# A change to a kernel

A Trainium2 kernel in raw Bass. Each change is traced through the code before it is run; then its result is given, and at the end why.

## The inputs

From the reference program:

~~~python
D_MODEL = 1024
BATCH = 1
SEQ = 256
DEPTH = 2
GRID_W = 64
CTX_LEN = 256
EPS = 1e-6
N_BRANCH = 4
BRANCH_W = 512
POOL_GROUPS = 4
POOL_GC = BRANCH_W // POOL_GROUPS
POOL_WINDOWS = (2, 4, 8, 16)
DIFF_HEADS = 4
DIFF_DH = 64
DIFF_DV = BRANCH_W // DIFF_HEADS
DIFF_QBLOCK = 128
ROPE_BASE = 10000.0
SGU_GROUPS = 4
SGU_GC = BRANCH_W // SGU_GROUPS
SGU_CHUNK = 128
NA_HEADS = 8
NA_DH = BRANCH_W // NA_HEADS
NA_WIN_R = 8
NA_WIN_C = 16
N_EXPERTS = 16
EC_CAPACITY = 2
D_EXPERT = 1024
COL_SIZES = (
    DIFF_HEADS * 2 * DIFF_DH,
    BRANCH_W,
    BRANCH_W,
    BRANCH_W,
    DIFF_HEADS * 2 * DIFF_DH,
    BRANCH_W,
    BRANCH_W,
    BRANCH_W,
    BRANCH_W,
    N_BRANCH * D_MODEL,
)
KV_COLS = sum(COL_SIZES[:4])
IN_COLS = sum(COL_SIZES)
kernel_name = "hybrid_gated_branch_dit_block"
_drawn_inputs = setup_inputs
def setup_inputs(seed: int = 0) -> dict:
    key = jax.random.key(seed)
    ks = jax.random.split(key, 24)
    nrm = lambda k, shape, s: jax.random.normal(k, shape, jnp.float32) * s
    D, L, E, F = D_MODEL, DEPTH, N_EXPERTS, D_EXPERT
    return {
        'x': nrm(ks[0], (BATCH, SEQ, D), 1.0),
        'c': nrm(ks[1], (BATCH, D), 1.0),
        'ctx': nrm(ks[2], (BATCH, CTX_LEN, D), 1.0),
        'c_ctx': nrm(ks[3], (D,), 1.0),
        'w_mod': nrm(ks[4], (L, D, 6 * D), 0.5 * D ** -0.5),
        'b_mod': nrm(ks[5], (L, 6 * D), 0.02),
        'norm1_g': 1.0 + nrm(ks[6], (L, D), 0.02),
        'norm2_g': 1.0 + nrm(ks[7], (L, D), 0.02),
        'w_in': nrm(ks[8], (L, D, IN_COLS), D ** -0.5),
        'pool_w': nrm(ks[9], (L, POOL_GROUPS, POOL_GC, POOL_GC), POOL_GC ** -0.5),
        'pool_scale': 1.0 + nrm(ks[10], (L, BRANCH_W), 0.1),
        'diff_lambda': nrm(ks[11], (L, 4, DIFF_DH), 0.1),
        'diff_subln_g': 1.0 + nrm(ks[12], (L, DIFF_DV), 0.02),
        'sgu_norm_g': 1.0 + nrm(ks[13], (L, BRANCH_W), 0.02),
        'sgu_w': nrm(ks[14], (L, SGU_GROUPS, SGU_CHUNK, SGU_CHUNK), SGU_CHUNK ** -0.5),
        'sgu_b': 1.0 + nrm(ks[15], (L, SGU_GROUPS, SGU_CHUNK), 0.1),
        'na_rpb': nrm(ks[16], (L, NA_HEADS, 2 * NA_WIN_R - 1, 2 * NA_WIN_C - 1), 0.1),
        'w_br': nrm(ks[17], (L, N_BRANCH, BRANCH_W, D), BRANCH_W ** -0.5),
        'w_out': nrm(ks[18], (L, D, D), D ** -0.5),
        'router_w': nrm(ks[19], (L, D, E), D ** -0.5),
        'moe_w1': nrm(ks[20], (L, E, D, F), D ** -0.5),
        'moe_w3': nrm(ks[21], (L, E, D, F), D ** -0.5),
        'moe_w2': nrm(ks[22], (L, E, F, D), F ** -0.5),
        'final_g': 1.0 + nrm(ks[23], (D,), 0.02),
    }
def setup_inputs(seed=0):
    import zlib
    import numpy as np
    out = dict(_drawn_inputs(seed))
    spreads = {}
    factors = {'norm1_g': 5.33,
     'norm2_g': 5.848,
     'diff_lambda': 3.451,
     'diff_subln_g': 8.0,
     'sgu_norm_g': 8.0,
     'sgu_b': 3.22,
     'na_rpb': 8.0,
     'final_g': 2.908}
    for name, (base, spread) in spreads.items():
        noise = np.random.default_rng([zlib.crc32(name.encode()), seed]).standard_normal(out[name].shape)
        drawn = base * np.exp(spread * noise) if base else spread * noise
        out[name] = __import__('jax').numpy.asarray(drawn.astype(out[name].dtype))
    for name, factor in factors.items():
        out[name] = (out[name] * factor).astype(out[name].dtype)
    return out
~~~

## The kernel

This version passes the check below. Parts that the changes do not touch are left out, as marked.

~~~python
import math
from contextlib import ExitStack
import numpy as np
import concourse.bass as bass
from concourse import mybir
D = 1024
T = 256
L = 2
GRID_W = 64
BW = 512
NBR = 4
E = 16
# ... lines 13 to 17 left out
KD = D // 128
NEG = -1.0e30
NSLOT = 6
ESLOT = 12
GROUPS = [("su", "f", 3584), ("sv", "t", 4096), ("pz", "f", 3072), ("dk", "f", 0), ("dv", "t", 512),
# ... lines 23 to 25 left out
NW = 4 * len(GROUPS)
NC_ALL = NW + NBR * KD + KD
MERGE_ORDER = (0, 2, 1, 3)
C_ID, C_FLIP, C_PERM = 0, 128, 256
C_COS, C_SIN = 384, 640
C_TRI, C_ONE = 896, 1024
C_IOTA, C_MASK = 1152, 1184
# ... lines 33 to 39 stand in the diff
S_ALL = 48
# ... lines 41 to 73 left out
        self.sem, self.per_layer = sem, per_layer
    def at(self, layer, count):
        return self.sem, sum(self.per_layer[:layer]) + count
# ... lines 77 to 88 left out
        units.append(dict(u, bank=4 + na % 4, order=na))
# ... lines 90 to 115 left out
    blocks = attention_blocks(l)
    nb = len(blocks)
# ... lines 118 to 128 left out
def mod_steps(l):
    first = [(l, q) for q in range(3 * KD, 5 * KD)] + ([(l + 1, q) for q in range(2 * KD)] if l + 1 < L else [])
    second = [(l, q) for q in range(2 * KD, 3 * KD)] + [(l, q) for q in range(5 * KD, 6 * KD)]
    return first, second
def merge_steps(l):
    first, second = mod_steps(l)
    half, slots = 2 * KD, attention_slots(l)
    steps, m = [], 0
    for n in range(NBR * KD):
# ... lines 138 to 143 left out
        u["mod"] = [(m_ + (0 if n < half else len(first)), todo[m_])
# ... lines 145 to 150 stand in the diff
    ALU = mybir.AluOpType
    AX = mybir.AxisListType
    ds = bass.ds
    ctx = ExitStack()
    with ctx:
        def sb(name, shape, dt=f32, where=ctx):
            return where.enter_context(nc.sbuf_tensor(name, shape, dt))
        def signal(name, *per_layer):
            return Signal(ctx.enter_context(nc.semaphore(name)), list(per_layer))
        def counter(name):
            return ctx.enter_context(nc.semaphore(name))
# ... lines 162 to 164 left out
        cst = sb("cst", [128, C_ALL])
        par = sb("par", [128, P_ALL])
# ... lines 167 to 169 left out
        work = sb("work", [128, 9, 512])
        small = sb("small", [128, 256])
        cond = sb("cond", [128, KD, 32])
# ... lines 173 to 179 stand in the diff
        msk = sb("msk", [128, 2, 2 * E])
        place = sb("place", [128, 2, 2, E])
        with ExitStack() as mixers:
            wr = sb("wr", [128, 2, 2, 1024], f32r, mixers)
            hTr = sb("hTr", [128, 2, KD, 2 * T], f32r, mixers)
# ... lines 185 to 187 left out
        PS = ctx.enter_context(nc.psum_tensor("PS", [128, 8, 512], f32))
        def unit_of(i, n=1):
            return arena[:, i:i + n, :].rearrange("p a b -> p (a b)")
# ... lines 191 to 193 left out
        branches = unit_of(0, 4).rearrange("p (i k t) -> p i k t", i=NBR, k=4)
        nab = nab_all[:, :].rearrange("p (h n) -> p h n", h=8)
        x_flat = x[:, :, :].rearrange("p a b -> p (a b)")
        mT = [x_flat[:, :].rearrange("p (k t) -> p k t", k=KD), x_flat[:, 2 * D:].rearrange("p (k t) -> p k t", k=KD)]
        g1b = unit_of(6).rearrange("p (a b) -> p a b", a=2)
        htmp = unit_of(6).rearrange("p (a b) -> p a b", a=4)
# ... lines 200 to 219 left out
        ss, ms, rstd = small[:, 0:4], small[:, 4:8], small[:, 8:12]
        half = small[:, 12:16]
        nmx = small[:, 16:20].rearrange("p (a b) -> p a b", a=2)
# ... lines 223 to 232 left out
        p_t = work[:, 0:4, :].rearrange("p (a b) c -> p a b c", a=2)
# ... lines 234 to 239 stand in the diff
        loaded = [counter(f"slot_loaded{i}") for i in range(NSLOT)]
# ... lines 241 to 243 left out
        x_loaded = counter("x_loaded")
# ... lines 245 to 249 left out
        MOD0 = 2 * KD
        MS = [MOD0 + sum(len(x_) for x_ in mod_steps(0)), sum(len(x_) for x_ in mod_steps(1))]
        mod_sum = signal("mod_sum", *MS)
        mod_part = signal("mod_part", *MS)
        mod_cols = signal("mod_cols", 3, 1)
        mod_ready = signal("mod_ready", 3, 1)
        NGB = [KD * streams(l) + KD for l in range(L)]
        gate_bc = signal("gate_bc", *NGB)
# ... lines 258 to 265 stand in the diff
        tmp_dve = signal("tmp_dve", *[2 * n for _, _, n in norms[:4]])
        h_hi = signal("h_hi", *[4 * n for _, _, n in norms[:4]])
        h_lo = signal("h_lo", *[4 * n for _, _, n in norms[:4]])
        w_hi = signal("w_hi", NC_ALL, NC_ALL)
        w_lo = signal("w_lo", NC_ALL, NC_ALL)
        chunk_sum = signal("chunk_sum", NC_ALL, NC_ALL)
        rw_hi = signal("rw_hi", 1, 1)
# ... lines 273 to 277 left out
        dve_step = counter("dve_step")
# ... lines 279 to 288 left out
        BL = [attention_blocks(l) for l in range(L)]
        NB = [len(b) for b in BL]
        TU = [tr_units(l) for l in range(L)]
        scores = signal("scores", *NB)
        maxes = signal("maxes", *NB)
        exps = signal("exps", *NB)
        probs = signal("probs", *NB)
        tr_made = signal("tr_made", *[len(u) for u, _ in TU])
        at_act = signal("at_act", *[n["act"] for _, n in TU])
# ... lines 298 to 304 left out
        NM = NBR * KD
        projs = signal("projs", NM, NM)
        sigs = signal("sigs", NM, NM)
        gated = signal("gated", NM, NM)
        merged = signal("merged", NM, NM)
        m_hi = signal("m_hi", KD, KD)
# ... lines 311 to 317 stand in the diff
        aff_ready = signal("aff_ready", 1, 1)
# ... lines 319 to 351 left out
        def item(kind, l, idx, release):
            item_at[kind, l, idx] = (len(items) % NSLOT, len(items) // NSLOT)
            items.append((kind, l, idx, release))
# ... lines 355 to 369 stand in the diff
                if n < MOD0:
                    return 0, n
                n -= MOD0
# ... lines 373 to 378 stand in the diff
            n = {"act": 0, "dve": 0}
# ... lines 380 to 384 left out
        def _(sync):
# ... lines 386 to 390 left out
            def load_items(lo, hi):
                for n in range(lo, hi):
# ... lines 393 to 408 left out
                    elif idx < NW + NM:
# ... lines 410 to 412 left out
                        dst = dst.rearrange("p (k n) -> p k n", k=KD)
                    else:
                        src = w_out_v[l, idx - NW - NM]
                    sync.dma_start(dst, src).then_inc(loaded[n % NSLOT], 16)
# ... lines 417 to 425 stand in the diff
                at_item = end
# ... lines 427 to 446 left out
        def _(pe):
            def mm(o, a, b, first, last):
                return nc.tensor.matmul(o, a, b, start=first, stop=last)
            def take(key):
                slot, use = item_at[key]
                pe.wait_ge(loaded[slot], 16 * (use + 1))
                return ring[:, slot, :]
            def three(o, wh, wl, ah, al, first, last, weights_move):
                if weights_move:
                    mm(o, ah, wh, first, False)
                    mm(o, ah, wl, False, False)
                    return mm(o, al, wh, False, last)
                mm(o, wh, ah, first, False)
                mm(o, wh, al, False, False)
                return mm(o, wl, ah, False, last)
# ... lines 462 to 480 left out
                        i.then_inc(mod_cols.sem, 1)
# ... lines 482 to 494 stand in the diff
                        nc.tensor.matmul(o[32 * j:32 * j + 32, :], cond[:, k, :], w[:, k * 128:(k + 1) * 128],
                                         start=(kk == 0), stop=(kk == 1 and j > 0), tile_position=(0, 32 * j),
                                         skip_group_check=True)
# ... lines 498 to 505 stand in the diff
                            for j in range(2):
                                i = nc.tensor.transpose(PS[:, 4 * s + kp, kk * T + j * 128:kk * T + (j + 1) * 128],
                                                        xn[:, 2 * s + j, (2 * kp + kk) * 128:(2 * kp + kk + 1) * 128],
                                                        ident)
                        i.then_inc(xt_ready.sem, 1)
# ... lines 511 to 525 stand in the diff
                for u in units:
# ... lines 527 to 600 left out
                def values(b):
                    kind, s, qt, h = blocks[b]
                    nkt, m0 = (4, 0) if s == 0 else (2, 2)
                    g = b // 4
                    if b % 4 == 0 and g >= 1:
                        pe.wait_ge(*o_norm.at(l, g))
                    mine = [u for u in tr if u["kind"] == "p" and u["b"] == b]
                    for u in mine:
                        pe.wait_ge(*own(u, at_act, at_dve).at(l, u["nth"]))
                    for u in mine:
                        w = 128 // len(mine)
                        c = h * 128 + u["a"] * w
                        v = region["dv"] if kind == "diff" else region["nv"]
                        for kt in range(nkt):
                            i = mm(PS[:, 4, c:c + w], at[:, u["t"] % 2, kt * 128:(kt + 1) * 128],
                                   v[:, m0 + kt, c:c + w], kt == 0, kt == nkt - 1)
                    i.then_inc(pv.sem, 1)
# ... lines 618 to 623 left out
                    i.then_inc(tr_made.sem, 1)
# ... lines 625 to 635 stand in the diff
                done = MOD0 if l == 0 else 0
                open_mod = None
# ... lines 638 to 670 stand in the diff
                for s in range(7):
                    pe.sem_inc(e_freed[s], 1)
# ... lines 673 to 687 left out
                pe.wait_ge(*mix_sum.at(l, 2 * NT[l]))
                pe.sem_inc(chunk_sum.sem, 1)
# ... lines 690 to 707 stand in the diff
                                            aff[:, j, 0:NS, :].rearrange("p a b -> p (a b)"), ident)
# ... lines 709 to 785 left out
        def _(act):
# ... lines 787 to 790 left out
            def high(l, j):
                if j >= NC_ALL:
                    return
                slot, use = item_at["chunk", l, j]
                act.wait_ge(loaded[slot], 16 * (use + 1))
# ... lines 796 to 825 stand in the diff
                tok = NS * T
                if l:
                    act.wait_ge(*comb_x.at(l - 1, 2 * NT[l - 1] * NP[l - 1]))
                squares(2 * l, 2)
                high(l, 0)
                high(l, 1)
# ... lines 832 to 838 stand in the diff
                n_aux = 0
# ... lines 840 to 918 left out
# ... lines 919 to 931 stand in the diff
                                act.wait_ge(*gate_bc.at(l, bc + 1))
                                dst = g1b[:, s, (q % KD) * 128:(q % KD + 1) * 128] if q // KD == 2 else \
# ... lines 934 to 936 left out
                for _, (ml, q) in MERGE[l][-1]["mod"]:
                    for s in range(streams(ml) if q // KD == 2 else 1):
                        act.wait_ge(*gate_bc.at(l, bc + 1))
                        dst = g1b[:, s, (q % KD) * 128:(q % KD + 1) * 128] if q // KD == 2 else \
                            g2r[:, (q % KD) * 128:(q % KD + 1) * 128]
                        nc.scalar.activation(dst, PS[:, bc % 2, 0:128], ACT.Copy).then_inc(gate_rows.sem, 1)
                        bc += 1
# ... lines 944 to 960 stand in the diff
# ... lines 961 to 978 left out
        def _(pool):
            steps = [0]
            def step(ins):
                steps[0] += 1
                ins.then_inc(pool_step, 1)
                pool.wait_ge(pool_step, steps[0])
# ... lines 985 to 993 left out
# ... lines 994 to 999 stand in the diff
            for l in range(L):
                NS = streams(l)
                tok = NS * T
# ... lines 1003 to 1010 stand in the diff
# ... lines 1011 to 1038 left out
                pool.tensor_tensor(tb, tb, cst[:, C_MASK:C_MASK + GRID_W].unsqueeze(1).broadcast_to([128, 48, GRID_W]),
                                   ALU.add).then_inc(bias_masked.sem, 1)
# ... lines 1041 to 1050 stand in the diff
            def step(ins):
                steps[0] += 1
                ins.then_inc(dve_step, 1)
                dve.wait_ge(dve_step, steps[0])
            def low(l, j):
                if j >= NC_ALL:
                    return
                slot, _ = item_at["chunk", l, j]
                dve.wait_ge(*w_hi.at(l, j + 1))
                nc.vector.tensor_tensor(wr[:, j % 2, 1, :], ring[:, slot, :], wr[:, j % 2, 0, :].bitcast(f32),
# ... lines 1061 to 1067 stand in the diff
                g0 = (S_N1 if norm == 0 else S_N2) + KD * ml
                step(nc.vector.tensor_scalar(modA[:, norm, :, :], cols[:, 1, :, :], 1.0, None, ALU.add))
# ... lines 1070 to 1114 stand in the diff
                step(nc.vector.tensor_tensor(lt, lp[:, :, 0, :], lp[:, :, 1, :], ALU.mult))
                nc.vector.reduce_sum(lam[:, 0:2], lt, axis=AX.X).then_inc(lam_prod.sem, 1)
# ... lines 1117 to 1124 left out
                for pos, u in enumerate(units):
# ... lines 1126 to 1180 left out
                    if u["kind"] == "w" and u["name"] == "pz" and u["ch"] == 3:
                        dve.wait_ge(*v_rstd.at(l, 1))
                        for m in range(2 * NS):
                            nc.vector.tensor_scalar(v_[:, m, :], v_[:, m, :], vmv[:, m, 0:1], vrstd[:, m:m + 1],
                                                    ALU.subtract, ALU.mult).then_inc(v_norm.sem, 1)
# ... lines 1186 to 1199 stand in the diff
                        nk = 2 * T if s == 0 else T
                        dve.wait_ge(*exps.at(l, b + 1))
                        if kind == "diff":
# ... lines 1203 to 1207 left out
                            nc.vector.scalar_tensor_tensor(out=p_t[:, b % 2, 0, 0:nk], in0=p_t[:, b % 2, 1, 0:nk],
                                                           scalar=r_[:, 1:2], in1=p_t[:, b % 2, 0, 0:nk],
                                                           op0=ALU.mult, op1=ALU.add).then_inc(probs.sem, 1)
# ... lines 1211 to 1216 stand in the diff
                        nkt = 4 if blocks[u["b"]][1] == 0 else 2
# ... lines 1218 to 1243 left out
                                .then_inc(o_norm.sem, 1)
# ... lines 1245 to 1294 stand in the diff
                                     negate=True).then_inc(r_max.sem, 1)
                dve.wait_ge(*r_exp.at(l, NT[l]))
                step(nc.vector.reciprocal(rinv[:, 0:NT[l]], rsum[:, 0:NT[l]]))
                for m in range(NT[l]):
                    ins = nc.vector.tensor_scalar(aff[:, m % 2, m // 2, :], rex[:, m, :], rinv[:, m:m + 1], None, ALU.mult)
# ... lines 1300 to 1377 left out
    par = np.zeros((L, 128, P_ALL), np.float32)
# ... lines 1379 to 1393 left out
    d.update(par=par, stay=stay, cst=shape_constants(), final_g=np.ascontiguousarray(wide(a["final_g"])))
# ... lines 1395 to 1406 left out
~~~

## The check

Each version is built for the chip and then run in the instruction-level simulator with its race detector on. The run must end, and the outputs must be finite and agree with the reference within bounds. A version can fail by a data race, a semaphore race, a deadlock, NaN or inf, wrong values, a read of memory that it has not written, or a refusal by the build. The simulator fills memory that was never written with NaN and refuses most reads of bytes that still belong to an earlier tile.

## Change 1, to the kernel above

~~~diff
--- before.py
+++ after.py
@@ -33,7 +33,8 @@
 C_SELC, C_SELR, C_SELY = 1248, 1250, 1506
 C_CNT = 1634
 C_ALL = C_CNT + 4 * 16
-P_POOLW, P_SGUW, P_SGUB, P_LAM, P_RW = 0, 512, 1024, 1536, 1792
+P_POOLW, P_SGUW, P_RW, P_SGUB, P_LAM = 0, 512, 1024, 1152, 1664
+RW_COLS = KD * E + 128 - E
 P_PSC, P_SUBG, P_SGUG = 1920, 1924, 1925
 P_ALL = 1929
 S_N1, S_N2, S_C = 0, 16, 32
@@ -145,6 +146,13 @@
                     for m_ in range(at_ * len(todo) // half, (at_ + 1) * len(todo) // half)]
         steps.append(u)
     return steps
+def unit_events(u):
+    events = [("gates", 0), ("gates", 1), ("proj", None)] + [("mod", m) for m in u["mod"]]
+    n, k, order = len(u["att"]), len(events), []
+    for i, e in enumerate(events):
+        order.append(e)
+        order += [("att", u["att"][j]) for j in range(n) if (j + 1) * k // n - 1 == i]
+    return order
 def build(nc, A, out):
     f32, f32r = mybir.dt.float32, mybir.dt.float32r
     ACT = mybir.ActivationFunctionType
@@ -173,7 +181,7 @@
         modp = sb("modp", [128, 2, 128])
         modA = sb("modA", [128, 2, 2, KD])
         modB = sb("modB", [128, 2, 2, KD])
-        rwr = sb("rwr", [128, 2, 128], f32r)
+        rwr = sb("rwr", [128, 2, RW_COLS], f32r)
         selp = sb("selp", [128, 256])
         rex = sb("rex", [128, 4, E])
         aff = sb("aff", [128, 2, 2, E])
@@ -234,6 +242,7 @@
         at = work[:, 4:6, :]
         on = work[:, 6, :]
         sgt = work[:, 7:9, :]
+        mix_tmp = lambda c: unit_of(7)[:, 1024 + 512 * (c % 2):1536 + 512 * (c % 2)]
         vtmp = work[:, 7:9, :]
         NT = [2 * streams(l) for l in range(L)]
         norms = [(0, 0, 2), (0, 1, streams(0)), (1, 0, 2), (1, 1, streams(1)), (2, 0, 1)]
@@ -258,8 +267,7 @@
         gate_rows = signal("gate_rows", *NGB)
         NN = [2 * n for _, _, n in norms]
         sq_done = signal("sq_done", *NN)
-        ms_done = signal("ms_done", *[1] * 5)
-        rstd_done = signal("rstd_done", *[1] * 5)
+        rstd_done = signal("rstd_done", *[n for _, _, n in norms])
         xn_ready = signal("xn_ready", *NN)
         xt_ready = signal("xt_ready", *[4 * n for _, _, n in norms[:4]])
         tmp_act = signal("tmp_act", *[2 * n for _, _, n in norms[:4]])
@@ -311,7 +319,10 @@
         m_lo = signal("m_lo", KD, KD)
         x_back = counter("x_back")
         mix_sum = signal("mix_sum", *[2 * n for n in NT])
+        mix_gated = signal("mix_gated", *[2 * n for n in NT])
         mix_x = signal("mix_x", *[2 * n for n in NT])
+        logitsT = signal("logitsT", 1, 1)
+        logits_copied = signal("logits_copied", 1, 1)
         logits = signal("logits", 1, 1)
         r_max = signal("r_max", 1, 1)
         r_exp = signal("r_exp", *NT)
@@ -355,15 +366,15 @@
         for n in range(MOD0):
             item("mod", 0, n, mod_sum.at(0, n + 1))
         for l in range(L):
-            for q in range(NW):
+            for q in range(NW + 2):
                 item("chunk", l, q, w_lo.at(l, q + 1))
             done = MOD0 if l == 0 else 0
             for u in MERGE[l]:
-                item("chunk", l, NW + u["n"], w_lo.at(l, NW + u["n"] + 1))
                 item("br", l, u["n"], projs.at(l, u["n"] + 1))
+                item("chunk", l, NW + u["n"] + 2, w_lo.at(l, NW + u["n"] + 3))
                 for m_, _ in u["mod"]:
                     item("mod", l, done + m_, mod_sum.at(l, done + m_ + 1))
-            for k in range(KD):
+            for k in range(2, KD):
                 item("chunk", l, NW + NM + k, w_lo.at(l, NW + NM + k + 1))
         def mod_of(l, n):
             if l == 0:
@@ -373,6 +384,8 @@
             first, second = mod_steps(l)
             return (first + second)[n]
         block = ctx.enter_context(nc.Block())
+        def mod_bank(l, n):
+            return 5 + n % 2 if l == 0 and n < MOD0 else 7
         def own(u, a, d):
             return a if u["by"] == "act" else d
         def last_of(units, name, kind):
@@ -417,9 +430,10 @@
             sync.dma_start(stay[:, :], A["stay"]).then_inc(consts_loaded, 16)
             sync.dma_start(cst[:, :], A["cst"]).then_inc(consts_loaded, 16)
             sync.dma_start(bm[:, :, :], A["b_mod"].rearrange("l (a b) -> a l b", b=128)).then_inc(consts_loaded, 16)
+            load_items(0, 4)
             sync.dma_start(x[:, 0:2, :], A["x"].rearrange("o (m p) d -> p (o m) d", p=128)).then_inc(x_loaded, 16)
             sync.dma_start(x[:, 2:4, :], A["ctx"].rearrange("o (m p) d -> p (o m) d", p=128)).then_inc(x_loaded, 16)
-            at_item = 0
+            at_item = 4
             for l in range(L):
                 end = max(n for n, it in enumerate(items) if it[1] == l) + 1
                 load_items(at_item, end)
@@ -482,13 +496,16 @@
             def mod_chunk(l, n):
                 ml, q = mod_of(l, n)
                 w = take(("mod", l, n))
-                if n:
+                start = l == 0 and n < MOD0
+                if start and n >= 2:
+                    pe.wait_ge(*mod_part.at(l, n - 1))
+                elif n and not start:
                     pe.wait_ge(*mod_part.at(l, n))
                 if l == 0 and n == MOD0:
                     pe.wait_ge(*mod_ready.at(0, 1))
                 if n == (MOD0 if l == 0 else 0) + len(mod_steps(l)[0]):
                     pe.wait_ge(*mod_ready.at(l, 3 if l == 0 else 1))
-                o = PS[:, 7, 0:128]
+                o = PS[:, mod_bank(l, n), 0:128]
                 for kk in range(2):
                     for j in range(4):
                         k = 4 * kk + j
@@ -498,8 +515,8 @@
                 nc.tensor.matmul(o[0:2, :], cst[0:48, C_ID + q:C_ID + q + 1].broadcast_to([48, 2]), bm[:, ml, :],
                                  start=False, stop=True, tile_position=(0, 0), skip_group_check=True)\
                     .then_inc(mod_sum.sem, 1)
-            def transposes(nn, n_streams):
-                for s in range(n_streams):
+            def transposes(nn, of_streams):
+                for s in of_streams:
                     pe.wait_ge(*xn_ready.at(nn, 2 * s + 2))
                     for kp in range(4):
                         for kk in range(2):
@@ -511,15 +528,17 @@
             pe.wait_ge(consts_loaded, 48)
             pe.wait_ge(cond_ready, 2)
             for n in range(MOD0):
+                mod_chunk(0, n)
                 if n:
                     mod_post(0, n - 1)
-                mod_chunk(0, n)
+                if n == MOD0 - 3:
+                    transposes(0, [0])
             mod_post(0, MOD0 - 1)
             pe.wait_ge(*mod_ready.at(0, 1))
             for l in range(L):
                 NS = streams(l)
                 tok = NS * T
-                transposes(2 * l, 2)
+                transposes(2 * l, [1] if l == 0 else [0, 1])
                 units, counts = WU[l]
                 pe.wait_ge(*h_lo.at(2 * l, 8))
                 seen = {"w": [], "aux": []}
@@ -625,11 +644,11 @@
                 def attention(slot):
                     if slot < nb:
                         score(slot)
+                    if 0 <= slot - 2 < nb:
+                        values(slot - 2)
                     for u in tr:
                         if u["slot"] == slot and u["kind"] == "p":
                             turn(u)
-                    if 0 <= slot - 2 < nb:
-                        values(slot - 2)
                     for u in tr:
                         if u["slot"] == slot and u["kind"] == "o":
                             turn_out(u)
@@ -638,33 +657,35 @@
                 pe.wait_ge(*pool_out.at(l, 4))
                 for u in MERGE[l]:
                     n, j, v = u["n"], NW + u["n"], u["v"]
-                    pe.wait_ge(*w_lo.at(l, j + 1))
-                    if n:
-                        pe.wait_ge(*sigs.at(l, n))
-                    for k in range(KD):
-                        i = three(PS[:, 5, 0:tok], wr[:, j % 2, 0, k * 128:(k + 1) * 128],
-                                  wr[:, j % 2, 1, k * 128:(k + 1) * 128], hTr[:, 0, k, 0:tok], hTr[:, 1, k, 0:tok],
-                                  k == 0, k == KD - 1, False)
-                    i.then_inc(chunk_sum.sem, 1)
-                    for slot in u["att"][0:1]:
-                        attention(slot)
-                    br = take(("br", l, n))
-                    if n:
-                        pe.wait_ge(*gated.at(l, n))
-                    if v == 0:
-                        if u["p"] >= 2:
-                            pe.wait_ge(*at_act.at(l, tr_n["act"]))
-                    for k in range(4):
-                        i = mm(PS[:, 6, 0:tok], br[:, k * 128:(k + 1) * 128],
-                               branches[:, MERGE_ORDER[u["p"]], k, 0:tok], k == 0, k == 3)
-                    i.then_inc(projs.sem, 1)
-                    for slot in u["att"][1:]:
-                        attention(slot)
-                    for m_, _ in u["mod"]:
-                        if open_mod is not None:
-                            mod_post(l, open_mod)
-                        mod_chunk(l, done + m_)
-                        open_mod = done + m_
+                    for what, arg in unit_events(u):
+                        if what == "gates":
+                            if arg == 0:
+                                pe.wait_ge(*w_lo.at(l, j + 1))
+                                if n:
+                                    pe.wait_ge(*sigs.at(l, n))
+                            for k in range(arg * KD // 2, (arg + 1) * KD // 2):
+                                i = three(PS[:, 5, 0:tok], wr[:, j % 2, 0, k * 128:(k + 1) * 128],
+                                          wr[:, j % 2, 1, k * 128:(k + 1) * 128], hTr[:, 0, k, 0:tok],
+                                          hTr[:, 1, k, 0:tok], k == 0, k == KD - 1, False)
+                            if arg == 1:
+                                i.then_inc(chunk_sum.sem, 1)
+                        elif what == "proj":
+                            br = take(("br", l, n))
+                            if n:
+                                pe.wait_ge(*gated.at(l, n))
+                            if v == 0 and u["p"] >= 2:
+                                pe.wait_ge(*at_act.at(l, tr_n["act"]))
+                            for k in range(4):
+                                i = mm(PS[:, 6, 0:tok], br[:, k * 128:(k + 1) * 128],
+                                       branches[:, MERGE_ORDER[u["p"]], k, 0:tok], k == 0, k == 3)
+                            i.then_inc(projs.sem, 1)
+                        elif what == "att":
+                            attention(arg)
+                        else:
+                            if open_mod is not None:
+                                mod_post(l, open_mod)
+                            open_mod = done + arg[0]
+                            mod_chunk(l, open_mod)
                 mod_post(l, open_mod)
                 pe.wait_ge(*projs.at(l, NM))
                 pe.wait_ge(*pv.at(l, nb))
@@ -690,18 +711,21 @@
                 for s in (7, 8):
                     pe.sem_inc(e_freed[s], 1)
                 pe.wait_ge(*mix_x.at(l, 2 * NT[l]))
-                transposes(2 * l + 1, NS)
+                transposes(2 * l + 1, range(NS))
                 pe.wait_ge(*h_lo.at(2 * l + 1, 4 * NS))
                 pe.wait_ge(*rw_lo.at(l, 1))
-                for m in range(NT[l]):
-                    for k in range(KD):
-                        i = three(PS[:, 0, m * E:(m + 1) * E], rwr[:, 0, k * E:(k + 1) * E], rwr[:, 1, k * E:(k + 1) * E],
-                                  hTr[:, 0, k, m * 128:(m + 1) * 128], hTr[:, 1, k, m * 128:(m + 1) * 128],
-                                  k == 0, k == KD - 1, True)
-                i.then_inc(logits.sem, 1)
-                pe.wait_ge(*logits.at(l, 1))
+                for k in range(KD):
+                    i = three(PS[:, 7, 0:tok], rwr[:, 0, k * E:k * E + 128], rwr[:, 1, k * E:k * E + 128],
+                              hTr[:, 0, k, 0:tok], hTr[:, 1, k, 0:tok], k == 0, k == KD - 1, False)
+                i.then_inc(logitsT.sem, 1)
+                pe.wait_ge(*logitsT.at(l, 1))
                 for s in (9, 10, 11):
                     pe.sem_inc(e_freed[s], 1)
+                pe.wait_ge(*logits_copied.at(l, 1))
+                for m in range(NT[l]):
+                    i = nc.tensor.transpose(PS[:, 0, m * E:(m + 1) * E], work[0:E, 8, m * 128:(m + 1) * 128],
+                                            cst[0:E, C_ID:C_ID + E])
+                i.then_inc(logits.sem, 1)
                 pe.wait_ge(*aff_ready.at(l, 1))
                 for j in range(2):
                     i = nc.tensor.transpose(PS[0:NS * E, 1, j * 128:(j + 1) * 128],
@@ -796,30 +820,38 @@
                 if j >= 2:
                     act.wait_ge(*chunk_sum.at(l, j - 1))
                 nc.scalar.activation(wr[:, j % 2, 0, :], ring[:, slot, :], ACT.Copy).then_inc(w_hi.sem, 1)
-            def squares(nn, n_streams):
+            def squares(nn, n_streams, written=None):
                 for m in range(2 * n_streams):
+                    if written is not None:
+                        act.wait_ge(*written.at(nn // 2, 2 * m + 2))
                     nc.scalar.activation(sq_junk, x[:, m, :], ACT.Square, accum_out=ss[:, m:m + 1])\
                         .then_inc(sq_done.sem, 1)
                     act.wait_ge(*sq_done.at(nn, m + 1))
             def modulate(nn, norm, n_streams):
-                for b in range(4 * n_streams):
+                def part_high(b):
+                    if b % 2:
+                        act.wait_ge(*tmp_dve.at(nn, b // 2 + 1))
+                    else:
+                        act.wait_ge(*tmp_act.at(nn, b // 2 + 1))
                     s, kp = b // 4, b % 4
-                    if b % 2 == 0:
-                        act.wait_ge(*xt_ready.at(nn, b + 1))
-                        if b >= 4:
-                            act.wait_ge(*h_lo.at(nn, b - 3))
-                        for kk in range(2):
-                            k = 2 * kp + kk
-                            ins = nc.scalar.activation(htmp[:, b % 4, kk * T:(kk + 1) * T], PS[:, b, kk * T:(kk + 1) * T],
-                                                       ACT.Identity, bias=modB[:, norm, s, k:k + 1],
-                                                       scale=modA[:, norm, s, k:k + 1])
-                        ins.then_inc(tmp_act.sem, 1)
-                        act.wait_ge(*tmp_act.at(nn, b // 2 + 1))
-                    else:
-                        act.wait_ge(*tmp_dve.at(nn, b // 2 + 1))
                     nc.scalar.activation(hTr[:, 0, 2 * kp:2 * kp + 2, s * T:(s + 1) * T],
                                          htmp[:, b % 4, :].rearrange("p (k t) -> p k t", k=2), ACT.Copy)\
                         .then_inc(h_hi.sem, 1)
+                for b in range(0, 4 * n_streams, 2):
+                    s, kp = b // 4, b % 4
+                    act.wait_ge(*xt_ready.at(nn, b + 1))
+                    if b >= 4:
+                        act.wait_ge(*h_lo.at(nn, b - 3))
+                    for kk in range(2):
+                        k = 2 * kp + kk
+                        ins = nc.scalar.activation(htmp[:, b % 4, kk * T:(kk + 1) * T], PS[:, b, kk * T:(kk + 1) * T],
+                                                   ACT.Identity, bias=modB[:, norm, s, k:k + 1],
+                                                   scale=modA[:, norm, s, k:k + 1])
+                    ins.then_inc(tmp_act.sem, 1)
+                    if b:
+                        part_high(b - 1)
+                    part_high(b)
+                part_high(4 * n_streams - 1)
             act.wait_ge(x_loaded, 32)
             for l in range(L):
                 NS = streams(l)
@@ -832,7 +864,7 @@
                 act.wait_ge(*mod_ready.at(0, 1 if l == 0 else 3))
                 modulate(2 * l, 0, 2)
                 act.wait_ge(par_loaded, 16 * (l + 1))
-                nc.scalar.activation(rwr[:, 0, :], par[:, P_RW:P_RW + KD * E], ACT.Copy).then_inc(rw_hi.sem, 1)
+                nc.scalar.activation(rwr[:, 0, :], par[:, P_RW:P_RW + RW_COLS], ACT.Copy).then_inc(rw_hi.sem, 1)
                 act.wait_ge(*lam_prod.at(l, 1))
                 nc.scalar.activation(lam[:, 2:4], lam[:, 0:2], ACT.Exp).then_inc(lam_exp.sem, 1)
                 units, counts = WU[l]
@@ -919,13 +951,16 @@
                 bc = 0
                 for u in MERGE[l]:
                     n = u["n"]
-                    act.wait_ge(*chunk_sum.at(l, NW + n + 1))
-                    if n >= 2:
-                        act.wait_ge(*merged.at(l, n - 1))
-                    nc.scalar.activation(sgt[:, n % 2, 0:tok], PS[:, 5, 0:tok], ACT.Sigmoid).then_inc(sigs.sem, 1)
-                    for slot in u["att"]:
-                        attention(slot)
-                    high(l, NW + n + 2)
+                    for what, arg in unit_events(u):
+                        if what == "att":
+                            attention(arg)
+                        elif what == "gates" and arg == 1:
+                            act.wait_ge(*chunk_sum.at(l, NW + n + 1))
+                            if n >= 2:
+                                act.wait_ge(*merged.at(l, n - 1))
+                            nc.scalar.activation(sgt[:, n % 2, 0:tok], PS[:, 5, 0:tok], ACT.Tanh, scale=0.5)\
+                                .then_inc(sigs.sem, 1)
+                            high(l, NW + n + 2)
                     if n >= 2 * KD + 1:
                         for _, (ml, q) in MERGE[l][n - 1]["mod"]:
                             for s in range(streams(ml) if q // KD == 2 else 1):
@@ -944,17 +979,18 @@
                 for k in range(KD):
                     act.wait_ge(*merged.at(l, NM - KD + k + 1))
                     act.wait_ge(*chunk_sum.at(l, NW + NM))
-                    nc.scalar.activation(hTr[:, 0, k, 0:tok], mT[l][:, k, :], ACT.Copy).then_inc(m_hi.sem, 1)
+                    nc.scalar.activation(hTr[:, 0, k, 0:tok], mT[l][:, k, :], ACT.Copy, scale=0.5).then_inc(m_hi.sem, 1)
                 if l == 0:
                     act.wait_ge(*m_lo.at(l, KD))
                     act.dma_start(x[:, 0:2, :], A["x"].rearrange("o (m p) d -> p (o m) d", p=128)).then_inc(x_back, 16)
                     act.dma_start(x[:, 2:4, :], A["ctx"].rearrange("o (m p) d -> p (o m) d", p=128)).then_inc(x_back, 16)
                 for k in range(2, KD):
                     high(l, NW + NM + k)
-                act.wait_ge(*mix_x.at(l, 2 * NT[l]))
-                squares(2 * l + 1, NS)
+                squares(2 * l + 1, NS, mix_x)
                 act.wait_ge(*mod_ready.at(l, 2 if l == 0 else 1))
                 modulate(2 * l + 1, 1, NS)
+                act.wait_ge(*logitsT.at(l, 1))
+                nc.scalar.activation(work[0:E, 8, 0:tok], PS[0:E, 7, 0:tok], ACT.Copy).then_inc(logits_copied.sem, 1)
                 act.wait_ge(*r_max.at(l, 1))
                 for m in range(NT[l]):
                     nc.scalar.activation(rex[:, m, :], PS[:, 0, m * E:(m + 1) * E], ACT.Exp, bias=rmx[:, m:m + 1],
@@ -994,6 +1030,11 @@
             def inverse_root(sq, mean, root, n, scale, ready):
                 step(pool.tensor_scalar(mean[:, 0:n], sq, scale, EPS, ALU.mult, ALU.add))
                 pool.tensor_tensor(root[:, 0:n], mean[:, 0:n], half[:, 0:n], ALU.pow).then_inc(ready, 1)
+            def norm_roots(nn, n_streams):
+                for s in range(n_streams):
+                    pool.wait_ge(*sq_done.at(nn, 2 * s + 2))
+                    c = slice(2 * s, 2 * s + 2)
+                    inverse_root(ss[:, c], ms[:, c], rstd[:, c], 2, 1.0 / D, rstd_done.sem)
             pool.memset(cond[:, :, :], 0.0).then_inc(cond_ready, 1)
             pool.memset(half, -0.5).then_inc(half_ready, 1)
             pool.wait_ge(half_ready, 1)
@@ -1003,8 +1044,9 @@
                 if l:
                     pool.wait_ge(*logits.at(l - 1, 1))
                 pool.dma_start(par[:, :], A["par"][l]).then_inc(par_loaded, 16)
-                pool.wait_ge(*sq_done.at(2 * l, 4))
-                inverse_root(ss[:, 0:4], ms, rstd, 4, 1.0 / D, rstd_done.sem)
+                norm_roots(2 * l, 2)
+                if l == 0:
+                    pool.wait_ge(*mod_ready.at(0, 1))
                 load_bias(l)
                 pool.wait_ge(*v_stats.at(l, 1))
                 inverse_root(vmv[:, 0:2 * NS, 1], vms, vrstd, 2 * NS, 1.0, v_rstd.sem)
@@ -1041,10 +1083,8 @@
                 for g in range(NG[l] // 2):
                     pool.wait_ge(*o_ss.at(l, g + 1))
                     inverse_root(oss[:, 0:4], oms, orstd, 4, 1.0 / 128, o_rstd.sem)
-                pool.wait_ge(*sq_done.at(2 * l + 1, 2 * NS))
-                inverse_root(ss[:, 0:2 * NS], ms, rstd, 2 * NS, 1.0 / D, rstd_done.sem)
-            pool.wait_ge(*sq_done.at(4, 2))
-            inverse_root(ss[:, 0:2], ms, rstd, 2, 1.0 / D, rstd_done.sem)
+                norm_roots(2 * l + 1, NS)
+            norm_roots(4, 1)
         @block.vector
         def _(dve):
             steps = [0]
@@ -1061,7 +1101,7 @@
                                         ALU.subtract).then_inc(w_lo.sem, 1)
             def mod_out(l, n):
                 dve.wait_ge(*mod_sum.at(l, n + 1))
-                nc.vector.tensor_copy(modp[:, n % 2, :], PS[:, 7, 0:128]).then_inc(mod_part.sem, 1)
+                nc.vector.tensor_copy(modp[:, n % 2, :], PS[:, mod_bank(l, n), 0:128]).then_inc(mod_part.sem, 1)
             def mod_columns(l, ml, norm, sec):
                 dve.wait_ge(*mod_cols.at(l, sec))
                 cols = PS[:, 7, 256 + 32 * norm:288 + 32 * norm].rearrange("p (a k s) -> p a s k", a=2, s=2)
@@ -1070,45 +1110,54 @@
                 for s in range(2):
                     step(nc.vector.tensor_tensor(modA[:, norm, s, :], modA[:, norm, s, :], stay[:, g0:g0 + KD], ALU.mult))
                 nc.vector.tensor_copy(modB[:, norm, :, :], cols[:, 0, :, :]).then_inc(mod_ready.sem, 1)
-            def normalise(nn, n_streams):
-                dve.wait_ge(*rstd_done.at(nn, 1))
-                for m in range(2 * n_streams):
+            def normalise(nn, s):
+                dve.wait_ge(*rstd_done.at(nn, s + 1))
+                for m in range(2 * s, 2 * s + 2):
                     nc.vector.tensor_scalar(xn[:, m, :], x[:, m, :], rstd[:, m:m + 1], None, ALU.mult)\
                         .then_inc(xn_ready.sem, 1)
             def modulate(nn, norm, n_streams):
-                for b in range(4 * n_streams):
+                def part_low(b):
                     s, kp = b // 4, b % 4
-                    if b % 2:
-                        dve.wait_ge(*xt_ready.at(nn, b + 1))
-                        if b >= 4:
-                            dve.wait_ge(*h_lo.at(nn, b - 3))
-                        for kk in range(2):
-                            k = 2 * kp + kk
-                            ins = nc.vector.tensor_scalar(htmp[:, b % 4, kk * T:(kk + 1) * T], PS[:, b, kk * T:(kk + 1) * T],
-                                                          modA[:, norm, s, k:k + 1], modB[:, norm, s, k:k + 1],
-                                                          ALU.mult, ALU.add)
-                        ins.then_inc(tmp_dve.sem, 1)
-                        dve.wait_ge(*tmp_dve.at(nn, b // 2 + 1))
                     dve.wait_ge(*h_hi.at(nn, b + 1))
                     nc.vector.tensor_tensor(hTr[:, 1, 2 * kp:2 * kp + 2, s * T:(s + 1) * T],
                                             htmp[:, b % 4, :].rearrange("p (k t) -> p k t", k=2),
                                             hTr[:, 0, 2 * kp:2 * kp + 2, s * T:(s + 1) * T].bitcast(f32),
                                             ALU.subtract).then_inc(h_lo.sem, 1)
+                for b in range(1, 4 * n_streams, 2):
+                    s, kp = b // 4, b % 4
+                    dve.wait_ge(*xt_ready.at(nn, b + 1))
+                    if b >= 4:
+                        dve.wait_ge(*h_lo.at(nn, b - 3))
+                    for kk in range(2):
+                        k = 2 * kp + kk
+                        ins = nc.vector.tensor_scalar(htmp[:, b % 4, kk * T:(kk + 1) * T], PS[:, b, kk * T:(kk + 1) * T],
+                                                      modA[:, norm, s, k:k + 1], modB[:, norm, s, k:k + 1],
+                                                      ALU.mult, ALU.add)
+                    ins.then_inc(tmp_dve.sem, 1)
+                    if b > 1:
+                        part_low(b - 2)
+                    part_low(b - 1)
+                part_low(4 * n_streams - 1)
             dve.wait_ge(consts_loaded, 48)
             for n in range(MOD0):
                 mod_out(0, n)
+                if n == MOD0 - 4:
+                    dve.wait_ge(x_loaded, 32)
+                    normalise(0, 0)
+                    normalise(0, 1)
             mod_columns(0, 0, 0, 1)
-            dve.wait_ge(x_loaded, 32)
             for l in range(L):
                 NS = streams(l)
                 tok = NS * T
                 lam_init = 0.8 - 0.6 * math.exp(-0.3 * l)
-                normalise(2 * l, 2)
+                if l:
+                    normalise(2 * l, 0)
+                    normalise(2 * l, 1)
                 low(l, 0)
                 low(l, 1)
                 modulate(2 * l, 0, 2)
                 dve.wait_ge(*rw_hi.at(l, 1))
-                nc.vector.tensor_tensor(rwr[:, 1, :], par[:, P_RW:P_RW + KD * E], rwr[:, 0, :].bitcast(f32), ALU.subtract)\
+                nc.vector.tensor_tensor(rwr[:, 1, :], par[:, P_RW:P_RW + RW_COLS], rwr[:, 0, :].bitcast(f32), ALU.subtract)\
                     .then_inc(rw_lo.sem, 1)
                 lp = par[:, P_LAM:P_LAM + 256].rearrange("p (a b c) -> p a b c", a=2, b=2)
                 lt = modp[:, 0, :].rearrange("p (a c) -> p a c", a=2)
@@ -1186,14 +1235,6 @@
                 blocks, nb = BL[l], NB[l]
                 tr, tr_n = TU[l]
                 def attention(i_):
-                    if i_ < nb:
-                        s = blocks[i_][1]
-                        nk = 2 * T if s == 0 else T
-                        dve.wait_ge(*scores.at(l, i_ + 1))
-                        if i_ >= 2:
-                            dve.wait_ge(*exps.at(l, i_ - 1))
-                        nc.vector.reduce_max(nmx[:, i_ % 2, :], PS[:, 0:2, 0:nk], axis=AX.X,
-                                             negate=True).then_inc(maxes.sem, 1)
                     b = i_ - 1
                     if 0 <= b < nb:
                         kind, s, qt, h = blocks[b]
@@ -1211,6 +1252,14 @@
                         else:
                             nc.vector.reciprocal(nar[:, (b // 4) % 4, 2 * h:2 * h + 2], rs[:, b % 2, :])\
                                 .then_inc(probs.sem, 1)
+                    if i_ < nb:
+                        s = blocks[i_][1]
+                        nk = 2 * T if s == 0 else T
+                        dve.wait_ge(*scores.at(l, i_ + 1))
+                        if i_ >= 2:
+                            dve.wait_ge(*exps.at(l, i_ - 1))
+                        nc.vector.reduce_max(nmx[:, i_ % 2, :], PS[:, 0:2, 0:nk], axis=AX.X,
+                                             negate=True).then_inc(maxes.sem, 1)
                     for u in tr:
                         if u["slot"] != i_ or u["by"] != "dve":
                             continue
@@ -1245,50 +1294,57 @@
                 done = MOD0 if l == 0 else 0
                 for u in MERGE[l]:
                     n, v = u["n"], u["v"]
-                    for slot in u["att"][0:1]:
-                        attention(slot)
-                    dve.wait_ge(*sigs.at(l, n + 1))
-                    dve.wait_ge(*projs.at(l, n + 1))
-                    if u["p"] == 0:
-                        nc.vector.tensor_tensor(mT[l][:, v, :], sgt[:, n % 2, 0:tok], PS[:, 6, 0:tok], ALU.mult)\
-                            .then_inc(gated.sem, 1)
-                        dve.wait_ge(*gated.at(l, n + 1))
-                        dve.sem_inc(merged.sem, 1)
-                    else:
-                        nc.vector.tensor_tensor(sgt[:, n % 2, 0:tok], sgt[:, n % 2, 0:tok], PS[:, 6, 0:tok], ALU.mult)\
-                            .then_inc(gated.sem, 1)
-                        dve.wait_ge(*gated.at(l, n + 1))
-                        nc.vector.tensor_tensor(mT[l][:, v, :], mT[l][:, v, :], sgt[:, n % 2, 0:tok], ALU.add)\
-                            .then_inc(merged.sem, 1)
-                    for slot in u["att"][1:]:
-                        attention(slot)
-                    for m_, (ml, q) in u["mod"]:
-                        if m_ == len(mod_steps(l)[0]):
-                            mod_columns(l, l, 1, 3 if l == 0 else 1)
-                            if l + 1 < L:
-                                mod_columns(l, l + 1, 0, 3)
-                        mod_out(l, done + m_)
-                    low(l, NW + n + 2)
+                    for what, arg in unit_events(u):
+                        if what == "att":
+                            attention(arg)
+                        elif what == "proj":
+                            dve.wait_ge(*sigs.at(l, n + 1))
+                            dve.wait_ge(*projs.at(l, n + 1))
+                            first = u["p"] == 0
+                            dst = mT[l][:, v, :] if first else sgt[:, n % 2, 0:tok]
+                            nc.vector.scalar_tensor_tensor(out=dst, in0=sgt[:, n % 2, 0:tok], scalar=1.0,
+                                                           in1=PS[:, 6, 0:tok], op0=ALU.add, op1=ALU.mult)\
+                                .then_inc(gated.sem, 1)
+                            low(l, NW + n + 2)
+                            dve.wait_ge(*gated.at(l, n + 1))
+                            if first:
+                                dve.sem_inc(merged.sem, 1)
+                            else:
+                                nc.vector.tensor_tensor(mT[l][:, v, :], mT[l][:, v, :], dst, ALU.add)\
+                                    .then_inc(merged.sem, 1)
+                        elif what == "mod":
+                            m_ = arg[0]
+                            if m_ == len(mod_steps(l)[0]):
+                                mod_columns(l, l, 1, 3 if l == 0 else 1)
+                                if l + 1 < L:
+                                    mod_columns(l, l + 1, 0, 3)
+                            mod_out(l, done + m_)
                 for k in range(KD):
                     dve.wait_ge(*m_hi.at(l, k + 1))
-                    nc.vector.tensor_tensor(hTr[:, 1, k, 0:tok], mT[l][:, k, :], hTr[:, 0, k, 0:tok].bitcast(f32),
-                                            ALU.subtract).then_inc(m_lo.sem, 1)
+                    nc.vector.scalar_tensor_tensor(out=hTr[:, 1, k, 0:tok], in0=mT[l][:, k, :], scalar=0.5,
+                                                   in1=hTr[:, 0, k, 0:tok].bitcast(f32), op0=ALU.mult,
+                                                   op1=ALU.subtract).then_inc(m_lo.sem, 1)
                 for k in range(2, KD):
                     low(l, NW + NM + k)
                 dve.wait_ge(*gate_rows.at(l, NGB[l]))
                 if l == 0:
                     dve.wait_ge(x_back, 32)
+                def residual(c):
+                    m, h = c // 2, c % 2
+                    dve.wait_ge(*mix_gated.at(l, c + 1))
+                    xs_ = x[:, m, h * 512:(h + 1) * 512]
+                    nc.vector.tensor_tensor(xs_, xs_, mix_tmp(c), ALU.add).then_inc(mix_x.sem, 1)
                 for c in range(2 * NT[l]):
-                    m, h = c // 2, c % 2
                     dve.wait_ge(*mix_sum.at(l, c + 1))
-                    t_ = work[:, 7 + c % 2, :]
                     if c >= 2:
                         dve.wait_ge(*mix_x.at(l, c - 1))
-                    step(nc.vector.tensor_tensor(t_, PS[:, c, :], g1b[:, m // 2, h * 512:(h + 1) * 512], ALU.mult))
-                    nc.vector.tensor_tensor(x[:, m, h * 512:(h + 1) * 512], x[:, m, h * 512:(h + 1) * 512], t_, ALU.add)\
-                        .then_inc(mix_x.sem, 1)
-                dve.wait_ge(*mix_x.at(l, 2 * NT[l]))
-                normalise(2 * l + 1, NS)
+                    nc.vector.tensor_tensor(mix_tmp(c), PS[:, c, :], g1b[:, c // 4, (c % 2) * 512:(c % 2 + 1) * 512],
+                                            ALU.mult).then_inc(mix_gated.sem, 1)
+                    if c:
+                        residual(c - 1)
+                residual(2 * NT[l] - 1)
+                for s in range(NS):
+                    normalise(2 * l + 1, s)
                 modulate(2 * l + 1, 1, NS)
                 dve.wait_ge(*logits.at(l, 1))
                 nc.vector.reduce_max(rmx[:, 0:NT[l]], PS[:, 0, 0:NT[l] * E].rearrange("p (m e) -> p m e", e=E), axis=AX.X,
~~~

### Trace

1. Inventory, in diff order.
- Constants: `P_RW` 1024, `P_SGUB` 1152, `P_LAM` 1664. `RW_COLS = 8*16+128-16 = 240`. `rwr` grows by 2*112*4 = 896 bytes per partition.
- `unit_events` is new. `mix_tmp` lies in `unit_of(7)`.
- `ms_done` goes. `rstd_done` counts streams. `mix_gated`, `logitsT`, `logits_copied` appear.
- Item order: two more chunks before the merge, then br before chunk. Four items load before `x`.
- `mod_bank` gives 5/6 at the start. Transposes take a stream list. PE merge follows `unit_events`, with `values` before `turn`.
- Router runs transposed through bank 7, `work[0:E, 8]`, then bank 0.
- ACT: `squares` waits per tile, `modulate` is skewed, Tanh replaces Sigmoid, halving moves to `m_hi`.
- Pool: `norm_roots` per stream; bias load waits for `mod_ready`.
- DVE: split `normalise`, skewed `modulate`, reordered attention, scalar_tensor_tensor gating, pipelined mix.

2. Parameters. Widths: 1024+128 = 1152, 1152+512 = 1664, 1664+256 = 1920 = `P_PSC`. No overlap. The widened router read covers columns 1024..1263, of which 112 belong to `P_SGUB`; `par` starts as `np.zeros` and is fully DMA-loaded before `par_loaded`, so the extras are finite. The last weight slice is 112..239, inside 240. The 896 bytes are small and the total cannot be formed.

3. Items. Does the ring block itself? With two mods a unit loads br n, chunk n+2, mod, mod. Six back from chunk n+2 is the second mod of n-2; six back from br n is the first mod of n-2; six back from the first mod of n is br n-1; six back from the second mod is chunk n+1. All are consumed in earlier events, or, for chunk n+1, by `low` of unit n-1. Units 30 and 31 emit `NW+NM` and `NW+NM+1`, and the tail starts at k=2. Nothing is missing or doubled. Items 0..3 need no release.

4. Start phase. Chunk 0 goes to bank 5, chunk 1 to bank 6; chunk 2 waits `mod_part.at(0, 1)`, so bank 5 has been copied. Chunk 15 waits for 14 copies. Is `modp[n % 2]` overwritten before `mod_post(n-2)` reads it? `mod_out(n)` waits for `mod_sum` n+1, whose matmul follows `mod_post(n-2)` on PE; the Trainium skill page on TensorE states that matmuls complete in program order. `mod_post` writes bank 7; its operand flags are in lines left out, so nothing is concluded from them. After n=13 PE transposes stream 0 into banks 0..3. DVE reaches `normalise(0, 0)` after `mod_out(0, 12)`, and PE at n=13 needs only 13 copies. `normalise` needs `rstd_done` 1, from Pool after two squares, which need `x_loaded`. No cycle. Pool waits for `mod_ready` only after `norm_roots`. Banks 4..7 are transposed after PE waits for `mod_ready.at(0, 1)`, so the DVE column read is finished.

5. Norms. `rstd_done` has per-layer counts 2, streams, 2, streams, 1, matching `norm_roots`. Pool writes `rstd[:, 2:4]` while DVE reads `rstd[:, 0:2]`: disjoint. `squares(2l+1)` waits `mix_x` 2m+2, when both halves of tile m are written. Does `sq_junk` alias something live? Its definition is left out; the new overlap with the mix makes that placement matter. The temporary leaves `work[:, 7:9]`. The final norm's DVE code is also left out; count 1 fits a direct `rstd_done.at(4, 1)` wait.

6. `modulate`, eight banks. ACT b=0 writes, high 0. ACT b=2: high 1 (needs `tmp_dve` 1), high 2. ACT b=4 waits `h_lo` 1, then high 3 and 4; b=6 waits `h_lo` 3, then high 5 and 6; last high 7. DVE b=1: low 0. DVE b=3: low 1, low 2. DVE b=5 waits `h_lo` 2, already issued, then low 3 (`h_hi` 4, ACT b=4), low 4. DVE b=7 waits `h_lo` 4, then low 5 and 6; last low 7. Each wait points backwards, and `htmp[b % 4]` is reused only after low b-4. The DVE wait on its own `tmp_dve` went, but `h_hi` of that part follows ACT's wait on it.

7. `unit_events`. Can a slot be dropped? It would need k < n. k is 5 in the first half of layer 0 and 4 in layer 1. The slots per unit come from lines left out. With n=3, k=5 the positions are 0, 2, 4. All three engines walk one order, so att waits stay on earlier or same events. The p=2 projection waits for every `at_act`; a single att in unit 16 would now follow it, but whether unit 16 has one is in omitted lines.

8. Bank 5's group is open between gates 0 and 1 while attention matmuls run. Does one clear its bits? The PSUM page says a first matmul clears bits over its own bank only. Printed attention output is banks 0, 1 and 4; the transposes' banks are left out. In the old order attention ran while ACT read bank 5 for the sigmoid, so a write there would have raced.

9. Attention. `values(slot-2)` before `turn`: it waits for copies of block slot-2. Probabilities of block b arise in DVE slot b+1; the unit's slot is set in omitted lines. If it is b+1 the move is harmless. DVE now waits `exps` i before the maximum of block i; those are blocks up to i-1, whose maxima were issued one slot earlier.

10. Gating. 1+tanh(z/2) is twice the sigmoid; `scale=0.5` in `m_hi` and `scalar=0.5` in `m_lo` both remove the factor. The operation has one PSUM input, which the Trainium skill page on PSUM permits. `gated` is waited on before `dst` is read. ACT reuses `sgt[n % 2]` after `merged` n-1, covering n-2. `low` waits for `w_hi` NW+n+3, issued by ACT in gates 1 of n.

11. Mix. c=2 waits `mix_x` 1, so `residual(0)` has released half 0 of `mix_tmp`; `residual(1)` waits `mix_gated` 2. The last, 2*NT-1, follows the loop. Offsets end at 2048, the unit width. `e_freed[0..6]` rise before the mix: could one cover unit 7? The slot map is left out; the choice of the upper half only would fit a lower half kept for something else, but that is unproven.

12. Router. `[128,128]` by `[128,tok]` fills bank 7 with at most 512 columns. Its former reader, DVE b=7, is covered by `h_lo` 4*NS; in the one-stream layer the last copy of bank 7 is covered by `mod_post`. Rows 0..15 are the logits. ACT copies them to `work[0:E, 8]`, PE waits `logits_copied`, then transposes 16 by 128 with a 16 by 16 identity into bank 0. `r_max` still waits for `logits`. hTr is released after `logitsT`, its last reader.

13. Weighing. No printed line yields a fault: counts close, the algebra closes, buffers have waits. The riskiest new access is the write of `mix_tmp` in unit 7 beside concurrent squares; its own reuse is closed by `dve.wait_ge(*mix_x.at(l, c - 1))`, while its aliasing rests on unseen lines. A race there would be the leading alternative; a deadlock from a unit slot or the final norm call comes second. The forecast is a pass.

Verdict before the run: it passes the check (chance of passing: 77 in 100).

### Result

The version failed with a data race.

~~~text
RaceCondition: Single-core race (core 0)
READ(modB) without proper synchronization with prior op WRITE(modB) which is DVE instruction #24, but this READ is only synchronized with DVE instructions through #23.
Prior Instruction I-10353 : DVE TensorCopy wait:S[dve_step]>=3 out=[dt.float32@modB_set:[[32, 128], [1, 16]]] in=[dt.float32@PS_set+3840:[[4096, 128], [1, 2], [2, 8]]]  update:S[mod_ready]++1
Current Instruction I-10359 : DVE TensorScalarPtr wait:S[xt_ready]>=2 out=[dt.float32@arena_set+12800:[[16384, 128], [1, 256]]] in=[dt.float32@PS_set+512:[[4096, 128], [1, 256]], dt.float32@modA_set+2:[[32, 128], [1, 1]], dt.float32@modB_set+2:[[32, 128], [1, 1]]] op0=AluOpType.mult reverse0=False op1=AluOpType.add reverse1=False apply_transpose=False is_tensor_scalar_addr=False is_scalar_tensor_tensor=False is_tensor_tensor_scan=False negate_second_output=False 
~~~

## Trying a fix

The message names two DVE instructions. The prior one, #24, is the `tensor_copy` into `modB` in `mod_columns(0, 0, 0, 1)`: 16 `mod_out` copies, 4 from `normalise` and 3 steps precede it. The current one reads `modB` for b=1 in `modulate`, after `xt_ready` 2, with DVE known only through #23. Formerly that wait sufficed, because every transpose followed PE's `mod_ready.at(0, 1)`. The change's `transposes(0, [0])` at `n == MOD0 - 3` raises `xt_ready` to 4 before the copy, so b=1 and b=3 lose that order. A repair must order this read after DVE's own copy, by a wait or an explicit drain. A wait directly after `mod_columns` keeps the early transposes. The later `mod_columns` calls need none: PE waits for their `mod_ready` counts in `mod_chunk` before the transposes that their readers await.

~~~diff
--- before.py
+++ after.py
@@ -1147,4 +1147,5 @@
                     normalise(0, 1)
             mod_columns(0, 0, 0, 1)
+            dve.wait_ge(*mod_ready.at(0, 1))
             for l in range(L):
                 NS = streams(l)
~~~

`mod_ready` reaches 1 through the copy just issued, so the wait cannot deadlock and orders all later DVE reads of `modB` after it. Later increments of `mod_ready` come from DVE after this wait, so they are safe. No count or space changes. The risk is a second fault hidden behind this early stop, most likely in the buffers of the mix or the reordered attention, whose aliases rest on left-out lines. A pass remains more likely than not. Chance of passing: 76 in 100.

The patched version passed the check.

The run confirms that the added wait removes the reported race and that no other fault stops the check; the patched version was not run on a chip. The patch cures the fault. It also holds `low(0, 0)` and `low(0, 1)` behind the copy, though neither reads `modB`. Of b=1 and b=3, which both lost the order through `xt_ready`, only b=1 was left unordered: before b=3, `part_low(0)` waits for `h_hi` 1.

## Why change 1 failed

The early transposes alone would not have raced. Two edges carried `mod_ready` to DVE in the passing kernel: `xt_ready`, and the loop's first block, b=0, where DVE waited for `h_hi` 1, which ACT raised after its own `mod_ready` wait. The change removed both from the front, the second by starting the skewed loop with b=1. `modA` was safe, since its writes go through `step(...)`, which waits.

The deciding rule, in the Trainium skill page on VectorE, is that program order on DVE does not make a write visible to a later read. That page also measured that one intervening DVE op removes the stale read, and two `low` operations intervene here. A chip would therefore probably be unharmed; not run.

The trace in hindsight. Step 6 missed the fault by omission. It said "Each wait points backwards" and followed `htmp`, `h_hi` and `h_lo`, but never asked who had ordered the `modA` and `modB` scalars before DVE's first read at b=1. It even recorded that DVE now starts at b=1, without noting that the old b=0 wait on `h_hi` had thereby left the front.

Step 4 placed stream 0 in banks 0..3 and only banks 4..7 after PE's wait for `mod_ready.at(0, 1)`, but tested only for a cycle and for the column read. It did not list who had relied on `xt_ready` implying `mod_ready`.

The printed `mod_columns`, with `step(...)` on `modA` and a bare `.then_inc(mod_ready.sem, 1)` on `modB`, showed the gap, and ACT's explicit wait had no DVE counterpart. Step 13's claim that no printed line yields a fault was false, and its leading alternative, a race on `mix_tmp`, was the wrong place; the patched version keeps that placement.

To carry over. When work is hoisted above a wait or a loop is skewed, list every operand of the new first instruction, per-partition scalars written by the same engine included, and find a wait that still covers each write. An engine that raises a semaphore has not thereby waited for it.
